# A change to a kernel

A Trainium2 kernel in raw Bass for eight cores. Each change is traced through the code before it is run; then its result is given, and at the end why.

## The inputs

From the reference program:

~~~python
D_MODEL = 1024
BATCH = 1
SEQ = 2048
DEPTH = 1
DN_HEADS = 4
DN_HEAD_DIM = 128
DN_WIDTH = DN_HEADS * DN_HEAD_DIM
CONV_WIDTH = 4
CHUNK = 64
DA_HEADS = 4
DA_QK_DIM = 64
DA_V_DIM = 2 * DA_QK_DIM
DA_WIDTH = DA_HEADS * DA_V_DIM
DA_QK_WIDTH = DA_HEADS * 2 * DA_QK_DIM
LAYER_INDEX = 0
LAMBDA_INIT = 0.8 - 0.6 * math.exp(-0.3 * LAYER_INDEX)
Q_BLOCK = 128
EPS = 1e-6
NEG_INF = -1e30
IN_SPLITS = (3 * DN_WIDTH, DN_WIDTH, DN_HEADS, DN_HEADS,
             DA_QK_WIDTH, DA_QK_WIDTH, DA_WIDTH, DA_WIDTH,
             D_MODEL, D_MODEL)
N_IN = sum(IN_SPLITS)
IN_SPLIT_IDX = [int(i) for i in np.cumsum(IN_SPLITS)[:-1]]
kernel_name = "hybrid_gdn_diffattn_gated_merge"
_drawn_inputs = setup_inputs
def setup_inputs(seed: int = 0) -> dict:
    key = jax.random.key(seed)
    ks = jax.random.split(key, 20)
    nrm = lambda k, shape, s: jax.random.normal(k, shape, jnp.float32) * s
    dt = jnp.exp(jax.random.uniform(ks[5], (DN_HEADS,), jnp.float32,
                                    math.log(1e-3), math.log(1e-1)))
    return {
        "x": nrm(ks[0], (BATCH, SEQ, D_MODEL), 1.0),
        "norm_w": 1.0 + nrm(ks[1], (D_MODEL,), 0.02),
        "w_in": nrm(ks[2], (D_MODEL, N_IN), D_MODEL ** -0.5),
        "conv_w": nrm(ks[3], (CONV_WIDTH, 3 * DN_WIDTH), CONV_WIDTH ** -0.5),
        "a_log": jnp.log(jax.random.uniform(ks[4], (DN_HEADS,), jnp.float32, 1.0, 16.0)),
        "dt_bias": dt + jnp.log(-jnp.expm1(-dt)),
        "dn_norm_w": 1.0 + nrm(ks[6], (DN_HEAD_DIM,), 0.02),
        "q_norm_w": 1.0 + nrm(ks[7], (DA_QK_DIM,), 0.02),
        "k_norm_w": 1.0 + nrm(ks[8], (DA_QK_DIM,), 0.02),
        "lambda_q1": nrm(ks[9], (DA_QK_DIM,), 0.1),
        "lambda_k1": nrm(ks[10], (DA_QK_DIM,), 0.1),
        "lambda_q2": nrm(ks[11], (DA_QK_DIM,), 0.1),
        "lambda_k2": nrm(ks[12], (DA_QK_DIM,), 0.1),
        "da_norm_w": 1.0 + nrm(ks[13], (DA_V_DIM,), 0.02),
        "w_out_a": nrm(ks[14], (DN_WIDTH, D_MODEL), DN_WIDTH ** -0.5),
        "w_out_b": nrm(ks[15], (DA_WIDTH, D_MODEL), DA_WIDTH ** -0.5),
        "w_out": nrm(ks[16], (D_MODEL, D_MODEL), D_MODEL ** -0.5),
    }
def setup_inputs(seed=0):
    import zlib
    import numpy as np
    out = dict(_drawn_inputs(seed))
    spreads = {}
    factors = {'norm_w': 3.575,
     'dn_norm_w': 27.694,
     'q_norm_w': 8.0,
     'k_norm_w': 8.0,
     'lambda_q1': 28.768,
     'lambda_k1': 43.231,
     'lambda_k2': 34.456,
     'da_norm_w': 35.109,
     'lambda_q2': 8.0}
    for name, (base, spread) in spreads.items():
        noise = np.random.default_rng([zlib.crc32(name.encode()), seed]).standard_normal(out[name].shape)
        drawn = base * np.exp(spread * noise) if base else spread * noise
        out[name] = __import__('jax').numpy.asarray(drawn.astype(out[name].dtype))
    for name, factor in factors.items():
        out[name] = (out[name] * factor).astype(out[name].dtype)
    return out
~~~

## The kernel

This version passes the check below. Parts that the changes do not touch are left out, as marked.

~~~python
from contextlib import ExitStack
import numpy as np
import concourse.bass as bass
from concourse import mybir
F32 = mybir.dt.float32
F32R = mybir.dt.float32r
BF16 = mybir.dt.bfloat16
ALU = mybir.AluOpType
ACT = mybir.ActivationFunctionType
AX_X = mybir.AxisListType.X
P = 128
CORES = 8
# ... lines 13 to 15 left out
HEADS = 4
# ... lines 17 to 22 left out
NB = 512
TG = SEQ // NB
# ... lines 25 to 84 left out
class Decay:
    V = ("bias", "neg", "abs", "max0", "one_plus", "g_pos", "g", "b_plus", "beta")
    A = ("exp_a", "exp_abs", "exp_b", "ln", "eg", "erest", "elast")
# ... lines 88 to 151 left out
def pool_pair_mask(nc, k, pool, s_m, room):
# ... lines 153 to 158 left out
    nc.gpsimd.tensor_copy(k.not_up_b[:, :, :], not_up[:, None, :].to_broadcast([P, NB // P, P])).then_inc(s_m, 1)
    pool.wait_ge(s_m, 3)
def phase_attn_proj(nc, k, ins, h_hi, h_lo, w_in, q_s, k_s, v_s):
    X_RING = 4
    CB = NB // P
# ... lines 164 to 175 left out
    first_of = {cat: next(n for n, (c, _) in enumerate(tiles) if c == cat) for cat in (V_, K_, Q_)}
    with ExitStack() as ctx:
# ... lines 178 to 190 left out
        ps = ctx.enter_context(nc.psum_tensor("ap_ps", [P, RING, NB], F32))
        psT = ctx.enter_context(nc.psum_tensor("ap_psT", [P, 2, NB], F32))
# ... lines 193 to 217 left out
        def _(sp):
            def load_w(cat):
                for j in range(PIECES):
                    rows = slice(j * PIECE, (j + 1) * PIECE)
# ... lines 222 to 265 left out
        def _(pool):
# ... lines 267 to 279 left out
        def _(act):
            def split_w(cat, pieces):
                for j in pieces:
# ... lines 283 to 287 left out
                    w = slice(0, width[cat])
# ... lines 289 to 314 left out
            for n, (cat, t) in enumerate(tiles):
# ... lines 316 to 326 left out
                if cat == V_:
                    if n >= 2:
                        act.wait_ge(s_vst[n % 2], n // 2 * 16)
                    bank = ps[:, n % 2 * 2, :]
                    nc.scalar.activation(k.ab[:, t, :], bank[:, 0:LOGITS], ACT.Copy)
                    nc.scalar.activation(v_out[:, n % 2, 0:VH - LOGITS], bank[:, LOGITS:VH], ACT.Copy).then_inc(s_va, 1)
# ... lines 333 to 345 left out
        def _(dve):
            def split_w(cat, pieces):
                w = slice(0, width[cat])
# ... lines 349 to 416 left out
        def _(pe):
# ... lines 418 to 436 left out
            for n, (cat, t) in enumerate(tiles):
                rows = slice(t * P, (t + 1) * P)
# ... lines 439 to 450 left out
                for c in range(KT):
# ... lines 452 to 454 left out
                    if cat == V_:
                        for half in range(2):
                            w = slice(half * VH, (half + 1) * VH)
                            last = split3(nc, ps[:, n % 2 * 2 + half, 0:VH], *stat, w_hi[:, c, w], w_lo[:, c, w], c == 0, c == KT - 1)
                    else:
                        w = slice(0, WIDTH)
# ... lines 461 to 469 left out
def phase_chan_proj(nc, k, h_hi, h_lo, w_in, a_s, qa_s, z_s, g_s):
# ... lines 471 to 486 left out
    for j in range(KV * TG + OWN_LAST):
        if j < KV * TG:
            kv = Turn()
            kv.own, kv.no, kv.tile, kv.group, kv.width, kv.lead = False, j, j // TG, j % TG, NB, 0
# ... lines 491 to 508 left out
    with ExitStack() as ctx:
# ... lines 510 to 514 left out
        acc, silu = sb("acc", [P, 2, NB]), sb("silu", [P, 2, NB])
        sq, out_t = sb("sq", [P, 2, NB]), sb("out_t", [P, 2, HEADS, P])
        row = sb("row", [P, ROWS, OWN])
        ss, rs, key_rs = (sb(n, [P, 2, NB // P]) for n in ("ss", "rs", "key_rs"))
# ... lines 519 to 521 left out
        ps = ctx.enter_context(nc.psum_tensor("cp_ps", [P, BANKS * NB], F32))
        ps_own = ctx.enter_context(nc.psum_tensor("cp_ps_own", [P, OWN_BANKS, NB], F32))
        psT = ctx.enter_context(nc.psum_tensor("cp_psT", [P, 2, NB], F32))
# ... lines 525 to 535 left out
        def bank(turn, back=0, start=0):
# ... lines 537 to 539 left out
            return ps[:, turn.no % BANKS * NB + at:turn.no % BANKS * NB + at + turn.width - start]
# ... lines 541 to 543 left out
        def _(sp):
# ... lines 545 to 555 left out
            for u in range(len(turns) + LAG + 1):
# ... lines 557 to 562 left out
                if done.conv:
                    v = number(convs, done)
                    sp.wait_ge(s_out, v + 1)
                    dst = qa_s[done.tile] if done.own else a_s[done.tile, done.group * NB:(done.group + 1) * NB, :]
# ... lines 567 to 575 left out
        def _(pool):
# ... lines 577 to 584 left out
        def _(act):
# ... lines 586 to 593 left out
            def start_taps(turn):
# ... lines 595 to 598 left out
                nc.scalar.activation(acc[:, v % 2, 0:turn.width], bank(turn), ACT.Copy,
# ... lines 600 to 612 left out
            def gate(turn):
# ... lines 614 to 617 left out
                if r < KV:
                    nc.scalar.activation(row[:, r % ROWS], bank(turn), ACT.Silu).then_inc(s_row, 1)
                else:
                    nc.scalar.activation(row[:, r % ROWS], bank(turn), ACT.Tanh, scale=0.5).then_inc(s_tanh, 1)
# ... lines 622 to 640 left out
        def _(dve):
# ... lines 642 to 646 left out
            def add_taps(turn):
                v = number(convs, turn)
                dve.wait_ge(s_tap3, v + 1)
                for i in range(HALO):
# ... lines 651 to 655 left out
                    nc.vector.scalar_tensor_tensor(part, bank(turn, back, start), taps[:, tap_tile(turn), TAPS - 1 - back:TAPS - back],
# ... lines 657 to 697 left out
                    split_w(tile)
                if late in normed:
                    norm_scale(late)
                if late and late.conv:
                    write_out(late)
                if turn in gate_rows[KV:]:
                    gate(turn)
        @block.tensor
        def _(pe):
            def project(turn):
                if turn.new_weights:
                    pe.wait_ge(s_wlo, tile_no[turn.own, turn.tile] + 1)
                if turn.own and turn.no >= OWN_BANKS:
                    old = own_units[turn.no - OWN_BANKS]
                    if old.conv:
                        pe.wait_ge(s_conv, (number(convs, old) + 1) * HALO)
                    elif number(gate_rows, old) < KV:
                        pe.wait_ge(s_row, number(gate_rows, old) + 1)
                    else:
                        pe.wait_ge(s_tanh, number(gate_rows, old) - KV + 1)
                if not turn.own and turn.no >= BANKS:
                    old = kv_units[turn.no - BANKS + (turn.group != TG - 1)]
                    pe.wait_ge(s_conv, (number(convs, old) + 1) * HALO)
                if turn.own:
                    t = slice(SEQ - OWN - turn.lead, SEQ)
                    out = ps_own[:, turn.no % OWN_BANKS, 0:OWN + turn.lead]
                else:
                    t = slice(turn.group * NB, (turn.group + 1) * NB)
                    out = bank(turn)
                hi, lo = weights(turn)
                for c in range(KT):
                    last = split3(nc, out, hi[:, c, :], lo[:, c, :], h_hi[:, c, t], h_lo[:, c, t], c == 0, c == KT - 1)
                last.then_inc(s_mm, 1)
            def transpose(turn):
                v = number(convs, turn)
                pe.wait_ge(s_silu, v + 1)
                if v >= 2:
                    pe.wait_ge(s_out, v - 1)
                for b in range(turn.width // P):
                    last = nc.tensor.transpose(psT[:, v % 2, b * P:(b + 1) * P], silu[:, v % 2, b * P:(b + 1) * P], k.ident[:, :])
                last.then_inc(s_tr, 1)
            for u in range(len(turns) + LAG):
                if u < len(turns):
                    project(turns[u])
                if u >= LAG and turns[u - LAG].conv:
                    transpose(turns[u - LAG])
class Steps:
    def __init__(self, names):
        self.names = names
        self.per_pass = len(names)
    def after(self, passes, name):
        return passes * self.per_pass + self.names.index(name) + 1
def phase_delta(nc, k, ins, a_s, qa_s, z_s, g_s, q_s, k_s, v_s):
    Q = NB // P
    PASSES, LAST = TG, TG - 1
    GROUPS = 2
    PER = PASSES // GROUPS
    OWN0 = Q - OT
    STREAMS = range(HEADS)
    PK = HEADS * Q
    GK = PER * PK
    BLK = 32
    HALF = P // 2
    STEPS = BLK - 2
# ... lines 762 to 769 stand in the diff
    span = lambda n, i=None: slice(n % PER * PK, (n % PER + 1) * PK) if i is None else slice(n % PER * PK + i * Q, n % PER * PK + (i + 1) * Q)
    at = lambda t, i: t // Q % PER * PK + i * Q + t % Q
    own = lambda t: t >= TT - OT
    with ExitStack() as ctx:
        sem = lambda n: ctx.enter_context(nc.semaphore("dl_" + n))
        sb = lambda n, s, d=F32: ctx.enter_context(nc.sbuf_tensor("dl_" + n, s, d))
        gt, not_up_b = k.gt, k.not_up_b
        dnw = sb("dnw", [P, 1])
        neg_eg = sb("neg_eg", [P, HEADS, TT])
        K, KT_ = sb("K", [P, PASSES, HEADS, Q, P]), sb("KT", [P, PASSES, HEADS, Q, P])
        V = sb("V", [P, PER, HEADS, Q, P])
        early = k.early_loads
        Y0, LT1, X, rows_in, Xc, A, T = early.dl
        LT, Y = [sb("LT0", [P, GK, P]), LT1], [Y0, sb("Y1", [P, GK, P])]
        Yc, T5 = early.dl_levels
        term = sb("term", [P, BLK * BLK // 4])
        late_w, late_row = sb("late_w", [P, KT, P]), sb("late_row", [P, OWN])
        Lg = sb("Lg", [P, HEADS, Q, P])
        T6 = Lg[:, :, :, :].rearrange("p h q t -> p (h q t)").rearrange("p (n f) -> p n f", n=PER)
        bias_in = Lg[:, :, :, :].rearrange("p h q t -> p (h q t)")
        S, vn = sb("S", [P, HEADS, P]), sb("vn", [P, HEADS, P])
        DI = sb("DI", [P, HEADS, OT, P])
        ss, rr = sb("ss", [P, HEADS, OT]), sb("rr", [P, HEADS, OT])
        quarter = lambda ap, j: ap[:, j * GK // 4:(j + 1) * GK // 4, :].rearrange("p (h c) t -> p h c t", h=HEADS)
        Qt, Qd, Z, AT = (quarter(LT[0], j) for j in range(4))
        eighth = lambda ap, n, j: ap[:, n, 2 * j:2 * j + 2].rearrange("p h q t -> p (h q) t").rearrange("p (h c) t -> p h c t", h=HEADS)
        QT = KT_[:, 0].rearrange("p h (j c) t -> p h j c t", j=2)
        oS, sq = eighth(K, 0, 0), eighth(K, 0, 1)
        on, oz = eighth(K, 1, 0), eighth(K, 1, 1)
        hi, lo = early.o_delta[:, :, 0, :], early.o_delta[:, :, 1, :]
        psA = [ctx.enter_context(nc.psum_tensor(f"dl_psA{i}", [P, NB], F32)) for i in STREAMS]
        psB = [ctx.enter_context(nc.psum_tensor(f"dl_psB{i}", [P, NB], F32)) for i in STREAMS]
        ps = lambda n: (psB, psA)[n % 2]
        s_w, s_k, s_v = sem("weight_loaded"), [sem(f"k_loaded{n}") for n in range(PASSES)], [sem(f"v_loaded{n}") for n in range(PASSES)]
        s_q = sem("qz_loaded")
        s_zero, s_state, s_neg = sem("zeros_written"), sem("state_zeroed"), sem("neg_decay")
        s_lg0 = sem("log_decay_first_pass")
        s_lg, s_dt, s_d = sem("log_decay"), sem("decay_summed"), sem("decay")
        s_tk, s_kt, s_g, s_di, s_lt = sem("keys_transposed"), sem("keys_copied"), sem("products"), sem("decay_kept"), sem("products_decayed")
        s_own, s_sum = sem("own_hidden_loaded"), sem("own_hidden_summed")
        s_lw = [sem(f"late_weights{i}_loaded") for i in range(3)]
        s_lm, s_lt_, s_lrow, s_lst = sem("late_projected"), sem("late_tanh"), sem("late_gate"), sem("late_stored")
        s_rows, s_in, s_sub, s_fwd, s_out = sem("rows_gathered"), sem("blocks_in"), sem("blocks_started"), sem("substituted"), sem("blocks_out")
        s_place = sem("blocks_placed")
        s_t5, s_t5c, s_y5, s_y5c = sem("level5_first"), sem("level5_first_copied"), sem("level5"), sem("level5_copied")
        s_t6, s_t6c, s_y6, s_y6c = sem("level6_first"), sem("level6_first_copied"), sem("level6"), sem("level6_copied")
        s_kd, s_qd = sem("keys_decayed"), sem("queries_decayed")
        s_ks, s_r, s_pv, s_vn, s_ps, s_S = sem("keys_state"), sem("residual"), sem("new_values"), sem("new_values_copied"), sem("state_product"), sem("state_added")
        s_tq, s_qt, s_aqk, s_at, s_o, s_oc = sem("queries_transposed"), sem("queries_copied"), sem("scores"), sem("scores_decayed"), sem("outputs"), sem("outputs_copied")
        s_sq, s_ss, s_ms, s_rr, s_on, s_to, s_oz, s_hi, s_lo = (sem(n) for n in (
            "squared", "summed", "mean", "rstd", "normed", "out_transposed", "gated", "out_hi", "out_lo"))
        own_hi, own_lo = (Y[1][:, j * GK // 2:(j + 1) * GK // 2, :].rearrange("p k t -> p (k t)") for j in range(2))
        hidden = own_hi.rearrange("p (c t) -> p c t", t=OWN)
        late_ring = [late_w[:, :, :]] + [own_lo.rearrange("p (r c n) -> p r c n", r=2, n=P)[:, r] for r in range(2)]
        late_bank = lambda f: psB[f % len(psB)][:, 0:OWN]
        block = ctx.enter_context(nc.Block())
        rows = lambda ap, n=Q: ap[:, None, :].to_broadcast([P, n, P])
        cols = lambda ap, n=Q: ap[:, :, None].to_broadcast([P, n, P])
        flat = lambda ap: ap.rearrange("p q t -> p (q t)")
        quad = lambda b: slice(b * BLK, (b + 1) * BLK)
        lowest, highest = slice(0, HALF), slice(HALF, P)
        bankKS, bankV, bankS = (lambda i, j=j: psA[i][:, j * P:(j + 1) * P] for j in range(3))
        bankO = lambda i: psB[i][:, 0:P]
        tiles32 = lambda ap: ap.rearrange("p (k t) -> p k t", t=BLK)
        tiles64 = lambda ap: ap.rearrange("p (k t) -> p k t", t=HALF)
        def level_banks(n):
            return (psA, psB), 2 * (n % PER)
        @block.sync
        def _(sp):
            def load_k(n):
                for i in STREAMS:
                    sp.dma_start(K[:, n, i], a_s[i, n * NB:(n + 1) * NB, :].rearrange("(q p) d -> p q d", p=P)).then_inc(s_k[n], 16)
            def load_v(n):
                if n >= PER:
                    sp.wait_ge(s_pv, ((n - PER + 1) * Q) * HEADS)
                for i in STREAMS:
                    sp.dma_start(V[:, n % PER, i], a_s[HEADS + i, n * NB:(n + 1) * NB, :].rearrange("(q p) d -> p q d", p=P)).then_inc(s_v[n], 16)
            def load_late(f):
                if f >= len(late_ring):
                    sp.wait_ge(s_lm, f - len(late_ring) + 1)
                elif f:
                    sp.wait_ge(s_sum, 1)
                col = COL_GB + D_MODEL - (LATE_GATES - f) * P
                sp.dma_start(late_ring[f % len(late_ring)], ins["w_in"].rearrange("(c p) n -> p c n", p=P)[:, :, col:col + P]).then_inc(s_lw[f % len(late_ring)], 16)
            def store_late(f):
                sp.wait_ge(s_lrow, f + 1)
                sp.dma_start(g_s[2 * D_MODEL // P - LATE_GATES + f], late_row[:, :]).then_inc(s_lst, 16)
            sp.sem_clear(k.chan_spent)
            stored = k.s_stored
            stored.wait(sp, stored.convs, stored.keys_end)
            load_k(0)
            load_k(1)
            with nc.allow_non_contiguous_dma(reason="one weight per partition, once"):
                sp.dma_start(dnw[:, :], ins["dn_norm_w"].rearrange("(p o) -> p o", o=1)).then_inc(s_w, 16)
            load_k(2)
            load_k(3)
            sp.wait_ge(k.s_own_stored, 2 * 16)
            for part, tile in enumerate((own_hi, own_lo)):
                sp.dma_start(tile, k.own_s[part]).then_inc(s_own, 16)
            load_late(0)
            stored.wait(sp, stored.convs, stored.convs_end)
            load_v(0)
            load_v(1)
            for f in range(1, len(late_ring)):
                load_late(f)
            for f in range(LATE_GATES):
                if f + len(late_ring) < LATE_GATES:
                    load_late(f + len(late_ring))
                store_late(f)
            stored.wait(sp, stored.rows, stored.rows_end)
            sp.wait_ge(s_y6, PARTS)
            for i in STREAMS:
                sp.dma_start(Qt[:, i], qa_s[i].rearrange("(q p) d -> p q d", p=P)).then_inc(s_q, 16)
                sp.dma_start(flat(Z[:, i]), z_s[i]).then_inc(s_q, 16)
# ... lines 884 to 890 stand in the diff
            early.load_keys(sp, k_s, 1, early.keys[1])
            early.load_values(sp, v_s, 0, early.values[:, :, :])
        @block.gpsimd
        def _(pool):
            def log_decay(n):
                for i in STREAMS:
                    pool.wait_ge(s_dt, upto(n - 1, i))
                    nc.gpsimd.tensor_tensor(Lg[:, i], rows(gt[:, :]), cols(k.g[:, i, n * Q:(n + 1) * Q]), ALU.mult).then_inc(s_lg, 1)
            def decay_own_keys():
                for i in STREAMS:
                    pool.wait_ge(s_tk, upto(LAST, i))
                    keys = K[:, LAST, i, OWN0:Q]
                    nc.gpsimd.tensor_tensor(keys, keys, cols(k.erest[:, i, TT - OT:TT], OT), ALU.mult).then_inc(s_kd, 1)
            k.s_stored.wait(pool, k.s_stored.convs, k.s_stored.convs_end)
            k.s_stored.wait(pool, k.s_stored.rows, k.s_stored.rows_end)
            nc.gpsimd.memset(Y[0][:, :, :], 0.0).then_inc(s_zero, 1)
            log_decay(1)
            nc.gpsimd.memset(X[:, :, :], 0.0).then_inc(s_zero, 1)
            log_decay(2)
            log_decay(3)
            for i in STREAMS:
                pool.wait_ge(s_d, upto(LAST, i))
                nc.gpsimd.tensor_tensor(DI[:, i], LT[LAST // PER][:, span(LAST, i), :][:, OWN0:Q, :], rows(k.ident[:, :], OT), ALU.add).then_inc(s_di, 1)
            decay_own_keys()
            for f in range(LATE_GATES):
                pool.wait_ge(s_lt_, f + 1)
                nc.gpsimd.tensor_scalar(late_row[:, :], late_row[:, :], 1.0, 0.5, ALU.add, ALU.mult).then_inc(s_lrow, 1)
            pool.wait_ge(s_lm, LATE_GATES)
            nc.gpsimd.memset(Y[1][:, :, :], 0.0).then_inc(s_zero, 1)
            pool.wait_ge(s_q, 2 * HEADS * 16)
            for i in STREAMS:
                nc.gpsimd.tensor_tensor(Qd[:, i], Qt[:, i], cols(k.eg[:, i, TT - OT:TT], OT), ALU.mult).then_inc(s_qd, 1)
            for i in STREAMS:
                pool.wait_ge(s_ms, i + 1)
                nc.gpsimd.tensor_tensor(rr[:, i], ss[:, i], k.minus_half[:, 0:OT], ALU.pow).then_inc(s_rr, 1)
            for i in STREAMS:
                pool.wait_ge(s_hi, i + 1)
                nc.gpsimd.tensor_tensor(lo[:, i], flat(oz[:, i]), hi[:, i].bitcast(F32), ALU.subtract).then_inc(s_lo, 1)
        @block.scalar
        def _(act):
            def copy(dst, src, scale=1.0):
                return nc.scalar.activation(dst, src, ACT.Copy, scale=scale)
            def prepare(n):
                for i in STREAMS:
                    act.wait_ge(s_dt, upto(n, i))
                    nc.scalar.activation(flat(LT[group(n)][:, span(n, i), :]), ps(n)[i][:, :], ACT.Exp).then_inc(s_d, 1)
                for i in STREAMS:
                    act.wait_ge(s_tk, upto(n, i))
                    copy(KT_[:, n, i].rearrange("p q t -> p (q t)"), ps(n)[i][:, :]).then_inc(s_kt, 1)
            def gather(n):
                act.wait_ge(s_lt, upto(n))
                if n >= PER:
                    act.wait_ge(s_in, group(n))
                for b in range(P // BLK):
                    copy(rows_in[quad(b), span(n), :], LT[group(n)][quad(b), span(n), quad(b)]).then_inc(s_rows, 1)
            def level5_first(n):
                (a, _), j = level_banks(n)
                act.wait_ge(s_t5, n + 1)
                copy(T5[quad(1), n % PER, :], a[j][quad(1), :])
                copy(T5[quad(3), n % PER, :], a[j + 1][quad(3), :]).then_inc(s_t5c, 1)
            def level5(n):
                (_, b), j = level_banks(n)
                g = group(n)
                if n == PER:
                    act.wait_ge(s_zero, 3)
                act.wait_ge(s_y5, n + 1)
                copy(X[quad(1), span(n), 0:BLK], tiles32(b[j][quad(1), :]), -1.0)
# ... lines 958 to 968 stand in the diff
                        step(n)
                for part in range(PARTS + BEHIND):
                    if part < PARTS:
                        level6_first(g, part)
                    if part >= BEHIND:
                        level6(g, part - BEHIND)
            def state(t):
                for i in STREAMS:
                    act.wait_ge(s_pv, t * HEADS + i + 1)
                    copy(vn[:, i], bankV(i), 1.0 if own(t) else k.erest[:, i, t:t + 1]).then_inc(s_vn, 1)
                if own(t):
                    for i in STREAMS:
                        act.wait_ge(s_o, (t - TT + OT) * HEADS + i + 1)
                        copy(oS[:, i, t - TT + OT], bankO(i)).then_inc(s_oc, 1)
                if t == LAST * Q:
                    for i in STREAMS:
                        act.wait_ge(s_tq, i + 1)
                        copy(QT[:, i].rearrange("p j c t -> p (j c t)"), psB[i][:, :]).then_inc(s_qt, 1)
            prepare(0)
            prepare(1)
            gather(0)
            gather(1)
            prepare(2)
            prepare(3)
            gather(2)
            gather(3)
            for f in range(LATE_GATES):
                act.wait_ge(s_lm, f + 1)
                if f:
                    act.wait_ge(s_lst, f * 16)
                nc.scalar.activation(late_row[:, :], late_bank(f), ACT.Tanh, scale=0.5).then_inc(s_lt_, 1)
            levels(0)
            for t in range(EARLY):
                state(t)
            levels(1)
            for t in range(EARLY, TT):
                state(t)
            for i in STREAMS:
                act.wait_ge(s_oc, OT * HEADS)
                nc.scalar.activation(sq[:, i], oS[:, i], ACT.Square).then_inc(s_sq, 1)
            for i in STREAMS:
                act.wait_ge(s_oz, i + 1)
                copy(hi[:, i], flat(oz[:, i])).then_inc(s_hi, 1)
        @block.vector
        def _(dve):
            for i in STREAMS:
                nc.vector.tensor_tensor(Lg[:, i], rows(gt[:, :]), cols(k.g[:, i, 0:Q]), ALU.mult).then_inc(s_lg0, 1)
            nc.vector.memset(S[:, :, :], 0.0).then_inc(s_state, 1)
            nc.vector.tensor_scalar(neg_eg[:, :, :], k.eg[:, :, :], -1.0, None, ALU.mult).then_inc(s_neg, 1)
            dve.wait_ge(s_w, 16)
            def products(n):
                for i in STREAMS:
                    dve.wait_ge(s_g, upto(n, i))
                    if n == LAST:
                        dve.wait_ge(s_di, i + 1)
                    lt = flat(LT[group(n)][:, span(n, i), :])
                    nc.vector.tensor_tensor(lt, ps(n)[i][:, :], lt, ALU.mult).then_inc(s_lt, 1)
            def blocks_in(g):
                dve.wait_ge(s_rows, (g + 1) * PER * (P // BLK))
                nc.vector.transpose(A[:, :, :], rows_in[:, :, :].rearrange("p k i -> p i k")).then_inc(s_in, 1)
                dve.wait_ge(s_in, g + 1)
                nc.vector.tensor_scalar(T[:, :, :], A[:, :, :], -1.0, None, ALU.mult).then_inc(s_sub, 1)
                dve.wait_ge(s_sub, 2 * g + 1)
                nc.vector.memset(T[:, :, :].rearrange("p i j -> p (i j)")[:, 0:BLK * BLK:BLK + 1], 1.0).then_inc(s_sub, 1)
                dve.wait_ge(s_sub, 2 * g + 2)
# ... lines 1034 to 1041 left out
            def blocks_out(g):
                dve.wait_ge(s_fwd, 2 * (g + 1) * STEPS)
                if g:
                    dve.wait_ge(s_y5, PER)
# ... lines 1046 to 1049 left out
                if g:
                    dve.wait_ge(s_t6, PARTS)
                for b in range(2):
                    nc.vector.tensor_copy(X[quad(b), :, quad(b)], Xc[quad(b), :, :]).then_inc(s_place, 1)
                for b in (2, 3, 0, 1):
                    nc.vector.tensor_copy(Y[g][quad(b), :, quad(b)], Yc[quad(b), :, :]).then_inc(s_place, 1)
            def residual(t):
                n, q = t // Q, t % Q
                dve.wait_ge(s_v[n], HEADS * 16)
                for i in STREAMS:
                    dve.wait_ge(s_ks, t * HEADS + i + 1)
                    v = V[:, n % PER, i, q, :]
# ... lines 1062 to 1084 left out
            for t in range(EARLY):
                residual(t)
                for _ in range(SHARE):
# ... lines 1088 to 1092 left out
            for t in range(EARLY, TT):
                residual(t)
                state(t)
                if t == LAST * Q + 1:
                    for i in STREAMS:
                        dve.wait_ge(s_aqk, i + 1)
                        nc.vector.tensor_tensor(flat(AT[:, i]), psB[i][:, 0:OWN], flat(DI[:, i]), ALU.mult).then_inc(s_at, 1)
            for i in STREAMS:
                dve.wait_ge(s_sq, i + 1)
                nc.vector.tensor_reduce(ss[:, i], sq[:, i], AX_X, ALU.add).then_inc(s_ss, 1)
                dve.wait_ge(s_ss, i + 1)
                nc.vector.tensor_scalar(ss[:, i], ss[:, i], 1.0 / HEAD, EPS, ALU.mult, ALU.add).then_inc(s_ms, 1)
            for i in STREAMS:
                dve.wait_ge(s_rr, i + 1)
                nc.vector.tensor_tensor(on[:, i], oS[:, i], cols(rr[:, i], OT), ALU.mult).then_inc(s_on, 1)
            for i in STREAMS:
                dve.wait_ge(s_to, i + 1)
                dve.wait_ge(s_q, 2 * HEADS * 16)
                nc.vector.scalar_tensor_tensor(flat(oz[:, i]), psA[i][:, 0:OWN], dnw[:, 0:1], flat(Z[:, i]), ALU.mult, ALU.mult).then_inc(s_oz, 1)
            dve.wait_ge(early.s_b, 16)
            nc.vector.tensor_copy(early.bias[:, :], bias_in).then_inc(early.s_bias, 1)
        @block.tensor
        def _(pe):
            def prepare(n):
                for i in STREAMS:
                    if n:
                        pe.wait_ge(s_lg, upto(n - 1, i))
                    else:
                        pe.wait_ge(s_lg0, i + 1)
                    if n >= 2:
                        pe.wait_ge(s_lt, upto(n - 2, i))
                    nc.tensor.matmul(ps(n)[i][:, :], k.ident_b[:, :], flat(not_up_b[:, :, :]), start=True, stop=False)
                    for q in range(Q):
                        last = nc.tensor.matmul(ps(n)[i][:, q * P:(q + 1) * P], Lg[:, i, q, :], k.tri_incl[:, :], start=False, stop=q == Q - 1)
                    last.then_inc(s_dt, 1)
                for i in STREAMS:
                    pe.wait_ge(s_k[n], HEADS * 16)
                    pe.wait_ge(s_d, upto(n, i))
                    for q in range(Q):
                        last = nc.tensor.transpose(ps(n)[i][:, q * P:(q + 1) * P], K[:, n, i, q, :], k.ident[:, :])
                    last.then_inc(s_tk, 1)
                for i in STREAMS:
                    pe.wait_ge(s_kt, upto(n, i))
                    for q in range(Q):
                        kt = KT_[:, n, i, q, :]
                        last = nc.tensor.matmul(ps(n)[i][:, q * P:(q + 1) * P], kt, kt, start=True, stop=True)
                    last.then_inc(s_g, 1)
            def level5_first(n):
                (a, _), j = level_banks(n)
                g, k0 = group(n), n % PER * PK
                if n % PER == 0:
                    pe.wait_ge(s_out, 2 * g + 1)
                for m in range(PK):
                    c = slice(m * BLK, (m + 1) * BLK)
                    nc.tensor.matmul(a[j][quad(1), c], LT[g][quad(0), k0 + m, quad(1)], Xc[quad(0), k0 + m, :], start=True, stop=True)
                    last = nc.tensor.matmul(a[j + 1][quad(3), c], LT[g][quad(2), k0 + m, quad(3)], Xc[quad(2), k0 + m, :], start=True, stop=True)
                last.then_inc(s_t5, 1)
            def level5(n):
                (_, b), j = level_banks(n)
                g, k0 = group(n), n % PER * PK
                pe.wait_ge(s_t5c, n + 1)
                if n == 0:
                    pe.wait_ge(s_lt_, LATE_GATES)
                if n % PER == 0:
                    pe.wait_ge(s_out, 2 * g + 2)
                for m in range(PK):
                    c = slice(m * BLK, (m + 1) * BLK)
                    t, y = T5[quad(1), n % PER, c], Yc[quad(1), k0 + m, :]
                    nc.tensor.matmul(b[j][quad(1), c], y, t, start=True, stop=True)
# ... lines 1162 to 1196 stand in the diff
                for i in STREAMS:
                    if t == 0:
                        pe.wait_ge(s_state, 1)
                    else:
                        pe.wait_ge(s_S, t * HEADS - HEADS + i + 1)
# ... lines 1202 to 1208 stand in the diff
                for i in STREAMS:
                    pe.wait_ge(s_vn, t * HEADS + i + 1)
                    if own(t):
                        c = t - TT + OT
                        if c == 0:
                            pe.wait_ge(s_at, i + 1)
                        else:
                            pe.wait_ge(s_oc, (c - 1) * HEADS + i + 1)
                        nc.tensor.matmul(bankO(i), QT[:, i, 1, c, :], S[:, i], start=True, stop=False)
                        nc.tensor.matmul(bankO(i), AT[:, i, c, :], vn[:, i], start=False, stop=True).then_inc(s_o, 1)
                    if t == TT - OT:
                        pe.wait_ge(s_kd, i + 1)
                    nc.tensor.matmul(bankS(i), K[:, n, i, q, :], vn[:, i], start=True, stop=True).then_inc(s_ps, 1)
# ... lines 1222 to 1228 stand in the diff
                                last = nc.tensor.transpose(psB[i][:, f:f + P], src[:, i, c, :], k.ident[:, :])
                        last.then_inc(s_tq, 1)
                if t == LAST * Q + 1:
                    for i in STREAMS:
                        pe.wait_ge(s_qt, i + 1)
                        for c in range(OT):
                            last = nc.tensor.matmul(psB[i][:, c * P:(c + 1) * P], KT_[:, LAST, i, OWN0 + c, :], QT[:, i, 0, c, :], start=True, stop=True)
                        last.then_inc(s_aqk, 1)
            def late_gate(f):
                pe.wait_ge(s_lw[f % len(late_ring)], (f // len(late_ring) + 1) * 16)
                if f >= len(psB):
                    pe.wait_ge(s_lt_, f - len(psB) + 1)
                for c in range(KT):
                    last = nc.tensor.matmul(late_bank(f), late_ring[f % len(late_ring)][:, c, :], hidden[:, c, :], start=c == 0, stop=c == KT - 1)
                last.then_inc(s_lm, 1)
            for n in range(PASSES):
                prepare(n)
            pe.wait_ge(s_sum, 1)
            pe.wait_ge(s_lt, upto(LAST - 1))
            for f in range(LATE_GATES):
                late_gate(f)
            levels(0)
            for t in range(EARLY):
                state(t)
            pe.wait_ge(s_S, EARLY * HEADS)
            levels(1)
            for t in range(EARLY, TT):
                state(t)
            for i in STREAMS:
                pe.wait_ge(s_on, i + 1)
                for c in range(OT):
                    last = nc.tensor.transpose(psA[i][:, c * P:(c + 1) * P], on[:, i, c, :], k.ident[:, :])
                last.then_inc(s_to, 1)
class Early:
    HALF_KEYS = SEQ // 2
    def tiles(self, nc, all_phases, ctx):
        sb = lambda n, s, d=F32R: ctx.enter_context(nc.sbuf_tensor("early_" + n, s, d, side="right"))
        with ExitStack() as before:
            dl = lambda n, s: before.enter_context(nc.sbuf_tensor("dl_" + n, s, F32, side="right"))
            gk, blk = 2 * HEADS * TT // 4, 32
            self.dl_levels = dl("Yc", [P, gk, blk]), dl("T5", [P, 2, gk * blk // 2])
            self.dl = dl("Y0", [P, gk, P]), dl("LT1", [P, gk, P]), dl("X", [P, gk, P // 2]),                 *(dl(n, [P, gk, blk]) for n in ("rows", "Xc", "A", "T"))
        self.o_delta = all_phases.enter_context(nc.sbuf_tensor("early_o_delta", [P, HEADS, 2, OWN], F32R, side="right"))
        self.keys = [sb("keys0", [P, 2, SEQ]), sb("keys1", [P, 2, SEQ])]
        self.values = sb("values", [P, TT, HEAD], F32)
        self.q, self.q_low = sb("q", [P, HEADS, 2, OWN]), sb("q_low", [P, HEADS, 2, OWN])
        self.bias = sb("bias", [P, SEQ], BF16)
    def semaphores(self, nc, ctx):
        sem = lambda n: ctx.enter_context(nc.semaphore("early_" + n))
        self.s_k = [[sem(f"k{h}_half{x}_loaded") for x in range(2)] for h in range(HEADS)]
        self.s_q, self.s_b, self.s_bias, self.s_v = sem("q_loaded"), sem("bias_loaded"), sem("bias_copied"), [sem("v_loaded0"), sem("v_loaded1")]
    def load_keys(self, sp, k_s, h, tile):
        for x in range(2):
            keys = slice(x * self.HALF_KEYS, (x + 1) * self.HALF_KEYS)
            for part in range(2):
                sp.dma_start(tile[part * QK:(part + 1) * QK, :, keys].bitcast(F32),
                             k_s[part, h][:, keys].rearrange("(c r) t -> r c t", c=2)).then_inc(self.s_k[h][x], 16)
    def load_values(self, sp, v_s, h, tile):
        sp.dma_start(tile, v_s[:, h * HEAD:(h + 1) * HEAD].rearrange("(t p) n -> p t n", p=P)).then_inc(self.s_v[h % 2], 16)
    def load_queries(self, sp, q_s):
        for part, tile in ((0, self.q), (1, self.q_low)):
            for half in range(2):
                for c in range(2):
                    sp.dma_start(tile[half * QK:(half + 1) * QK, :, c, :].bitcast(F32),
                                 q_s[part, :, c * QK:(c + 1) * QK, :].rearrange("h r t -> r h t")).then_inc(self.s_q, 16)
# ... lines 1294 to 1310 left out
        both = g_s.rearrange("(b n) p t -> n p b t", b=2)[n]
        sp.dma_start(self.gates[:, n % self.GATES], both).then_inc(self.s_gates[n % self.GATES], 16)
def phase_attention(nc, k, ins, q_s, k_s, v_s, z_s, g_s):
    GB = OT
    STEPS = HEADS * GB
# ... lines 1316 to 1320 left out
    width = lambda b, c: min(NB, (blk(b) + 1) * P - c * NB)
# ... lines 1322 to 1324 left out
    GROUPS = STEPS // GB
    S_RING, A_RING, W_RING, O_RING, G_RING = 2, 2, 4, 1, 2
# ... lines 1327 to 1364 left out
    with ExitStack() as ctx:
# ... lines 1366 to 1385 left out
        psS = ctx.enter_context(nc.psum_tensor("at_psS", [P, S_RING, 2, NB], F32))
        psA = ctx.enter_context(nc.psum_tensor("at_psA", [P, A_RING, 4, P], F32))
        psO = ctx.enter_context(nc.psum_tensor("at_psO", [P, O_RING, NB], F32))
# ... lines 1389 to 1400 left out
        def _(sp):
# ... lines 1402 to 1427 left out
        def _(pool):
# ... lines 1429 to 1436 left out
            def scale(y):
                b, c = CHUNKS[y]
                s, cols = b % EBUF, slice(c * NB, c * NB + width(b, c))
# ... lines 1440 to 1458 left out
        def _(act):
# ... lines 1460 to 1469 left out
            def exps(x):
# ... lines 1471 to 1474 left out
                for comp in range(2):
                    nc.scalar.activation(E[:, b % EBUF, comp, c * NB:c * NB + width(b, c)], psS[:, x % S_RING, comp, 0:width(b, c)],
                                                ACT.Exp, bias=negm[:, b % EBUF, comp, c:c + 1], accum_out=l[:, b % EBUF, comp, c:c + 1]).then_inc(s_ex, 1)
            def evacuate(y):
# ... lines 1479 to 1481 left out
                nc.scalar.activation(aT[:, y % W_RING, 0:n, :], psA[:, y % A_RING, 0:n, :], ACT.Copy).then_inc(s_ev, 1)
# ... lines 1483 to 1502 left out
        def _(dve):
# ... lines 1504 to 1543 left out
            def combine(y):
                b, c = CHUNKS[y]
                s, cols = b % EBUF, slice(c * NB, c * NB + width(b, c))
# ... lines 1547 to 1601 left out
        def _(pe):
# ... lines 1603 to 1607 left out
            def scores(x):
# ... lines 1609 to 1612 left out
                keys = slice(c * NB, c * NB + w)
                qcol = slice(b % GB * P, (b % GB + 1) * P)
# ... lines 1615 to 1625 left out
            def transpose(y):
# ... lines 1627 to 1629 left out
                for j in range(width(b, c) // P):
                    last = nc.tensor.transpose(psA[:, y % A_RING, j, :], E[:, b % EBUF, 0, c * NB + j * P:c * NB + (j + 1) * P], k.ident[:, :])
# ... lines 1632 to 1660 left out
def phase_output(nc, k, ins, g_s, out):
# ... lines 1662 to 1665 left out
    HALVES = D_MODEL // NB
# ... lines 1667 to 1671 left out
    with ExitStack() as ctx:
# ... lines 1673 to 1680 left out
        psX = ctx.enter_context(nc.psum_tensor("out_psX", [P, UNITS, NB], F32))
# ... lines 1682 to 1693 left out
        def _(sp):
# ... lines 1695 to 1710 left out
        def _(pool):
# ... lines 1712 to 1722 left out
        def _(act):
# ... lines 1724 to 1735 left out
        def _(dve):
# ... lines 1737 to 1755 left out
            for u in range(UNITS):
                i, cols = u // HALVES, slice(u % HALVES * NB, (u % HALVES + 1) * NB)
# ... lines 1758 to 1760 left out
        def _(pe):
            def branch(n, b):
                if n >= RING:
                    pe.wait_ge(s_t, n - RING + 1)
                cols = slice(n * P, (n + 1) * P)
# ... lines 1766 to 1773 left out
            def project(u):
                tok, cols = slice(u // HALVES * P, (u // HALVES + 1) * P), slice(u % HALVES * NB, (u % HALVES + 1) * NB)
# ... lines 1776 to 1790 left out
def build(nc, ins, out):
# ... lines 1792 to 1800 left out
    with ExitStack() as ctx:
# ... lines 1802 to 1821 left out
        k.gt, k.not_up_b = sb("gt", [P, P]), sb("not_up_b", [P, NB // P, P], BF16)
# ... lines 1823 to 1848 left out
    for core in range(CORES):
# ... lines 1850 to 1861 left out
~~~

## The check

Each version is built for the chip and then run in the instruction-level simulator with its race detector on. The run must end, and the outputs must be finite and agree with the reference within bounds. A version can fail by a data race, a semaphore race, a deadlock, NaN or inf, wrong values, a read of memory that it has not written, or a refusal by the build. The simulator fills memory that was never written with NaN and refuses most reads of bytes that still belong to an earlier tile. The race detector takes semaphore waits and drains, with what follows from them, as order. Queue order serves between TensorE's matmuls and transposes, except in the row-tile case below; on another engine it does not order a compute instruction's write after an earlier compute instruction's read, whatever the distance. It also counts as data races, when nothing orders them, two engines on one PSUM bank and 32-partition quadrant, reads included; two matmuls from different row tiles of one tiling mode into one bank and quadrant; and two Pool instructions in which different Q7 cores both read or both write the same 16 partitions, the cores being counted from each operand's start partition. A wait on an engine's compute instruction covers its earlier compute instructions. Most reads of SBUF or PSUM bytes last written under another tensor's name are refused, padding included.

## Change 1, to the kernel above

~~~diff
--- before.py
+++ after.py
@@ -762,8 +762,10 @@
     CHUNKS = range(TT)
     EARLY = PER * Q
     AT_ONCE = 9
-    PARTS = 2 * PER
+    PARTS = 4 * PER
     BEHIND = 2
+    PB = PER * PK // PARTS
+    part_of = lambda part: (part * PB // PK, part * PB % PK, part * PB * HALF // NB, part * PB * HALF % NB)
     SHARE = -(-(STEPS - AT_ONCE) // EARLY)
     upto = lambda n, i=HEADS - 1: n * HEADS + i + 1
     group = lambda n: n // PER
@@ -884,7 +886,7 @@
             load_v(2)
             load_v(3)
             sp.wait_ge(s_lst, LATE_GATES * 16)
-            sp.wait_ge(s_y6, 2 * PASSES)
+            sp.wait_ge(s_y6, PARTS * GROUPS)
             early.load_queries(sp, q_s)
             early.load_keys(sp, k_s, 0, early.keys[0])
             early.load_bias(sp, ins["key_bias"], bias_in)
@@ -958,11 +960,13 @@
                 copy(Y[g][quad(2), span(n), quad(3)], tiles32(b[j + 1][quad(2), :]), -1.0)
                 copy(Y[g][quad(0), span(n), quad(1)], tiles32(b[j][quad(0), :]), -1.0).then_inc(s_y5c, 1)
             def level6_first(g, part):
+                n, m, bank, c = part_of(part)
                 act.wait_ge(s_t6, g * PARTS + part + 1)
-                copy(T6[highest, part // 2, part % 2 * NB:(part % 2 + 1) * NB], psA[part][highest, :]).then_inc(s_t6c, 1)
+                copy(T6[highest, n, m * HALF:(m + PB) * HALF], psA[bank][highest, c:c + PB * HALF]).then_inc(s_t6c, 1)
             def level6(g, part):
+                _, _, bank, c = part_of(part)
                 act.wait_ge(s_y6, g * PARTS + part + 1)
-                copy(Y[g][lowest, part * PK // 2:(part + 1) * PK // 2, highest], tiles64(psB[part][lowest, :]), -1.0).then_inc(s_y6c, 1)
+                copy(Y[g][lowest, part * PB:(part + 1) * PB, highest], tiles64(psB[bank][lowest, c:c + PB * HALF]), -1.0).then_inc(s_y6c, 1)
             def levels(g):
                 for step in (level5_first, level5):
                     for n in range(g * PER, (g + 1) * PER):
@@ -1162,35 +1166,37 @@
                     nc.tensor.matmul(b[j + 1][quad(2), c], T5[quad(3), n % PER, c], Yc[quad(3), k0 + m, :], start=True, stop=True)
                     last = nc.tensor.matmul(b[j][quad(0), c], t, y, start=True, stop=True)
                 last.then_inc(s_y5, 1)
-            def level6_first(g, part, m):
-                if part % 2 == 0 and m == 0:
-                    pe.wait_ge(s_y5c, g * PER + part // 2 + 1)
-                if part == 0 and m == 0:
+            def level6_first(g, part, i):
+                n, m, bank, c = part_of(part)
+                if m == 0 and i == 0:
+                    pe.wait_ge(s_y5c, g * PER + n + 1)
+                if part == 0 and i == 0:
                     pe.wait_ge(s_place, 6 * g + 2)
-                k0 = part * PK // 2 + m
-                last = nc.tensor.matmul(psA[part][highest, m * HALF:(m + 1) * HALF], LT[g][lowest, k0, highest], X[lowest, k0, :], start=True, stop=True)
-                if m == PK // 2 - 1:
+                k0, c = part * PB + i, c + i * HALF
+                last = nc.tensor.matmul(psA[bank][highest, c:c + HALF], LT[g][lowest, k0, highest], X[lowest, k0, :], start=True, stop=True)
+                if i == PB - 1:
                     last.then_inc(s_t6, 1)
-            def level6(g, part, m):
-                if m == 0:
+            def level6(g, part, i):
+                n, m, bank, c = part_of(part)
+                if i == 0:
                     pe.wait_ge(s_t6c, g * PARTS + part + 1)
-                if part == 0 and m == 0:
+                if part == 0 and i == 0:
                     pe.wait_ge(s_place, 6 * g + 4)
-                k0 = part * PK // 2 + m
-                f = slice((part % 2 * PK // 2 + m) * HALF, (part % 2 * PK // 2 + m + 1) * HALF)
-                last = nc.tensor.matmul(psB[part][lowest, m * HALF:(m + 1) * HALF], T6[highest, part // 2, f], Y[g][highest, k0, highest], start=True, stop=True)
-                if m == PK // 2 - 1:
+                k0, c = part * PB + i, c + i * HALF
+                f = slice((m + i) * HALF, (m + i + 1) * HALF)
+                last = nc.tensor.matmul(psB[bank][lowest, c:c + HALF], T6[highest, n, f], Y[g][highest, k0, highest], start=True, stop=True)
+                if i == PB - 1:
                     last.then_inc(s_y6, 1)
             def levels(g):
                 for step in (level5_first, level5):
                     for n in range(g * PER, (g + 1) * PER):
                         step(n)
                 for part in range(PARTS + BEHIND):
-                    for m in range(PK // 2):
+                    for i in range(PB):
                         if part < PARTS:
-                            level6_first(g, part, m)
+                            level6_first(g, part, i)
                         if part >= BEHIND:
-                            level6(g, part - BEHIND, m)
+                            level6(g, part - BEHIND, i)
             def state(t):
                 n, q = t // Q, t % Q
                 g = group(n)
@@ -1202,7 +1208,7 @@
                     nc.tensor.matmul(bankKS(i), KT_[:, n, i, q, :], S[:, i], start=True, stop=True).then_inc(s_ks, 1)
                 for i in STREAMS:
                     if q == 0:
-                        pe.wait_ge(s_y6c, 2 * (n + 1))
+                        pe.wait_ge(s_y6c, PARTS // PER * (n + 1))
                         pe.wait_ge(s_place, 6 * (g + 1))
                     pe.wait_ge(s_r, t * HEADS + i + 1)
                     nc.tensor.matmul(bankV(i), Y[g][:, at(t, i), :], V[:, n % PER, i, q, :], start=True, stop=True).then_inc(s_pv, 1)
@@ -1222,7 +1228,7 @@
                 if t == LAST * Q:
                     for i in STREAMS:
                         pe.wait_ge(s_qd, i + 1)
-                        pe.wait_ge(s_y6c, 2 * PASSES)
+                        pe.wait_ge(s_y6c, PARTS * GROUPS)
                         for j, src in enumerate((Qt, Qd)):
                             for c in range(OT):
                                 f = (j * OT + c) * P
~~~

### Trace

Step 1. The diff, in its order.
- Constants: `PARTS = 4 * PER`, new `PB`, new lambda `part_of` returning (pass, block in pass, bank, column).
- Sync: the wait before `early.load_queries` becomes `s_y6` at `PARTS * GROUPS`.
- Scalar: `level6_first` and `level6` copy from `psA[bank]` and `psB[bank]` at column `c`, into `T6` and `Y[g]`.
- Tensor: both level 6 functions write `psA[bank]` and `psB[bank]` at `c`. The inner loop has `PB` trips.
- Tensor `state`: the waits on `s_y6c` become `PARTS // PER * (n + 1)` and `PARTS * GROUPS`.

Step 2. The numbers. SEQ 2048 and NB 512 give TG = 4, Q = 4, PASSES = 4 and PER = 2. Then PK = 16, GK = 32 and HALF = 64. The old PARTS is 4, with 8 blocks of 64 columns per part, which is 512 columns or one whole bank. The new PARTS is 8 and PB = 2 * 16 // 8 = 4, so a part is 256 columns. `part_of` gives:
- part 0: (0, 0, bank 0, column 0)
- part 1: (0, 4, bank 0, column 256)
- part 2: (0, 8, bank 1, column 0)
- part 3: (0, 12, bank 1, column 256)
- part 4: (1, 0, bank 2, column 0)
- part 7: (1, 12, bank 3, column 256)

All indices stay within four banks of 512 columns. Two consecutive parts now share one bank, where each part formerly had its own.

Step 3. Are shapes and operands right? In `T6[highest, n, m * HALF:(m + PB) * HALF]`, T6 has 2048 fp32 per partition split in two rows of 1024. Part 7 covers 768 to 1024 of row 1, which is in bounds. The source `psA[bank][highest, c:c + PB * HALF]` is 256 wide and matches. `Y[g][lowest, part * PB:(part + 1) * PB, highest]` is 64 x 4 x 64, and `tiles64` of 256 columns gives 4 x 64. For part 7 the blocks are 28 to 31 of 32. On the tensor engine `k0 = part * PB + i` runs 0 to 31, and `f` for part 3, i = 3 is 15 * 64 to 16 * 64, the same block as k0 = 15. The rebinding of `c` reads its old value on the right-hand side. The indexing computes what it did before.

Step 4. Do the counts follow the doubled increments? `s_t6`, `s_t6c`, `s_y6` and `s_y6c` each gain 8 per group, 16 in all. Sync waits `s_y6` at `PARTS` = 8, all of group 0, before loading Qt over LT[0]. The later wait is 16. The vector wait `s_t6` at `PARTS` for g = 1 is all of group 0. In `state`, n = 0 asks `s_y6c` for 4, which are parts 0 to 3, pass 0. For n = 1 it asks 8, for n = 3 it asks 16. The last wait, `PARTS * GROUPS`, is 16. Every printed count agrees. Lines 1046 to 1049 in `blocks_out` are left out, so any count there cannot be checked.

Step 5. Can it deadlock? The tensor engine at outer part 0 and 1 issues only `level6_first`. At part 2 it starts `level6(g, 0, 0)`, which needs `s_t6c` at 1. The scalar engine copies parts 0 and 1 first, each on its own `s_t6`, so this is met. For part 4, `m == 0` and i = 0 ask `s_y5c` for g * 2 + 2, produced by the scalar level 5 loop before any level 6 copy. At the tail, outer parts 8 and 9 issue `level6` for parts 6 and 7 on both engines. No cycle appears.

Step 6. Are the level 5 reads out of each bank before level 6 writes? Level 5 pass 0 uses banks 0 and 1, pass 1 uses banks 2 and 3. Parts 0 to 3 write banks 0 and 1 after `s_y5c` at g * PER + 1, and parts 4 to 7 write banks 2 and 3 after g * PER + 2. The scalar level 5 copies of those banks end with these increments, and its `level5_first` copies come earlier on that engine. The wait covers both.

Step 7. With two parts in one bank, is the scalar read of part 0 ordered against the tensor write of part 1? The tensor engine, g = 0, outer part 0, issues four matmuls into `psA[0][highest, 0:256]`; the fourth increments `s_t6` to 1. Outer part 1 then issues `nc.tensor.matmul(psA[bank][highest, c:c + HALF], ...)` with bank 0 and columns 256, 320, 384 and 448. Its waits are `if m == 0 and i == 0`, where m is 4, and `if part == 0 and i == 0`, where part is 1. Neither runs. No `level6` call lies in between, because `part >= BEHIND` begins at part 2.

On the scalar side, `act.wait_ge(s_t6, g * PARTS + part + 1)` asks 1 for part 0. It then reads `psA[0][highest, 0:256]`. That wait covers the four matmuls of part 0 and none of part 1. So the read neither follows the part 1 matmuls nor precedes them: the first tensor wait on `s_t6c` comes at `level6(0, 0, 0)`, after all part 1 matmuls and the first of part 2.

Step 8. Do disjoint columns save it? The Trainium skill's page on PSUM says that two engines on one bank and 32-partition quadrant collide even at different addresses, and it asks for guards by bank and quadrant. Both accesses are in bank psA[0], partitions 64 to 127, quadrants 2 and 3. Columns 0:256 against 256:512 do not separate them. The check counts exactly this as a data race. In the old form part 1 wrote `psA[1]`, so the copy of part 0 had its bank to itself.

Step 9. Does psB have the same pattern? `level6(0, 1, 0)` waits `s_t6c` at 2. The scalar order is first(0), first(1), first(2), level6(0), so `s_t6c` = 2 comes before the scalar read of `psB[0][lowest, 0:256]`. The tensor engine can therefore write `psB[0][lowest, 256:512]` while that read is under way. Its later waits on `s_t6c` at 3 do not cover this read for part 1 either. The pattern recurs for every odd part in both groups, with part 7 against part 6 in bank 3 as the last.

Step 10. Do the interleaved `level6_first` and `level6` matmuls clash with each other? They use different row tiles, lowest and highest, but write psA and psB, which are different banks. A `start=True` in the second half of a bank clears only status bits, and every product here is a single complete matmul, so values are kept. Nothing fails on this account.

Step 11. Weighing. Shapes, counts and bounds hold, and no deadlock is found. The values would be right if no collision occurred. The missing order between the scalar copy of an even part and the tensor writes of the next odd part holds on every schedule, since no wait stands between them. The first is `psA[0]`, partitions 64 to 127, in group 0 of level 6. The forecast is a data race in the form of a PSUM bank conflict.

Verdict before the run: it fails with a data race (chance of passing: 3 in 100).

### Result

The version failed with a data race.

~~~text
PsumBankConflict: PSUM bank conflict (core 0): Activation READ(dl_psA0) and the earlier PE WRITE(dl_psA0) both use PSUM bank 0, partitions 64-95, and nothing orders them: the earlier instruction is PE instruction #3275 and engine Activation is only synchronized with PE instructions through #3271.
Prior Instruction I-7339 :  PE Matmult out=[dt.float32@dl_psA0_set+33216:[[512, 64], [1, 64]]] in=[dt.float32@dl_X_set+448:[[2048, 64], [1, 64]], dt.float32@dl_LT0_set+960:[[4096, 64], [1, 64]]] start_tensor_calc=True stop_tensor_calc=True tile_size=(64, 64) tile_position=(0, 64)  update:S[dl_level6_first]++1
Current Instruction I-5944 : ACT Activation wait:S[dl_level6_first]>=1 out=[dt.float32@dl_Lg_set+131072:[[2048, 64], [1, 256]]] in=[dt.float32@dl_psA0_set+32768:[[512, 64], [1, 256]], 0, 1, 0] func=ActivationFunctionType.Copy  update:S[dl_level6_first_copied]++1
~~~

## Trying a fix

Steps 7 and 9 found it. PE #3275 writes `dl_psA0` column 448 (33216 - 32768), part 1's last block; the copy waits `s_t6` >= 1, covering only #3271. Rotating parts over four banks keeps the finer parts without new round trips, but banks 2 and 3 then need pass 1's `s_y5c`.

~~~diff
--- before.py
+++ after.py
@@ -766,5 +766,5 @@
     BEHIND = 2
     PB = PER * PK // PARTS
-    part_of = lambda part: (part * PB // PK, part * PB % PK, part * PB * HALF // NB, part * PB * HALF % NB)
+    part_of = lambda part: (part * PB // PK, part * PB % PK, part % HEADS, part // HEADS * PB * HALF)
     SHARE = -(-(STEPS - AT_ONCE) // EARLY)
     upto = lambda n, i=HEADS - 1: n * HEADS + i + 1
@@ -1169,6 +1169,6 @@
             def level6_first(g, part, i):
                 n, m, bank, c = part_of(part)
-                if m == 0 and i == 0:
-                    pe.wait_ge(s_y5c, g * PER + n + 1)
+                if part < HEADS and i == 0:
+                    pe.wait_ge(s_y5c, g * PER + bank // 2 + 1)
                 if part == 0 and i == 0:
                     pe.wait_ge(s_place, 6 * g + 2)
~~~

Part 4 reuses bank 0 only after `level6` of part 0 waited for its `s_t6c`. For `psB`, part 4's wait on `s_t6c` covers the scalar engine's earlier `level6` copy of part 0; later parts follow alike. Part 2 now waits for pass 1 of level 5, whose copies precede every level 6 copy, so no cycle arises. Blocks, counts and columns stay valid. The left-out lines of `blocks_out` are the main remaining risk. Chance of passing: 91 in 100.

The patched version passed the check.

The run confirms that the four-bank rotation ends both conflicts and keeps the eight parts; it was not run on a chip. But "banks 2 and 3 then need pass 1's `s_y5c`" is false: pass 0's count follows both `level5_first` copies from `psA`, and `level6` of part 2 awaits `s_t6c`, after Scalar's `level5` copies. The changed wait holds back only the first matmul of part 2: the next TensorE call, `level6(g, 0, 0)`, awaits part 0's `s_t6c`, which already follows pass 1's copies.

## Why change 1 failed

Two engines may not use one PSUM bank and 32-partition quadrant unordered, whatever the columns. The check and the Trainium skill's PSUM page both state it. Before the change each part of a group had its own bank in `psA` and in `psB`, so the next part's writes could not meet the previous copy. A chip would be harmed when the two accesses overlap: that page measures an error and wrong reads for TensorE write against ScalarE read.

The trace in hindsight. Steps 7 and 8 decided it and hold: the missing wait and the rule that columns do not separate. Step 9's second fault, in `psB`, is real by the printed waits, but the message does not name it; in the patched version parts 0 and 1 have different banks there too. Step 4 left open the counts in the left-out lines of `blocks_out`; the failing run does not settle them. The later pass, with `PARTS` unchanged, speaks for them in the simulator.

To carry over. When a change splits a PSUM bank's work into smaller parts with their own semaphore counts, check that the next part's writes to that bank and 32-partition quadrant are ordered after the other engine's read of the previous part, or give the next part another bank. Disjoint columns do not help.
